# A change to a kernel

A Trainium2 kernel in Tile. Each change is traced through the code before it is run; then its result is given, and at the end why.

## The inputs

From the reference program:

~~~python
D_MODEL = 1024
BATCH = 1
SEQ = 2048
DEPTH = 1
DEC_BATCH = 8
DEC_SEQ = 8
PAST_LEN = 16384
PAGE_SIZE = 128
MIX_W = D_MODEL
CONV_W = MIX_W // 2
RWKV_W = MIX_W - CONV_W
HEAD_DIM = 64
N_HEADS_RWKV = RWKV_W // HEAD_DIM
N_CONV_GROUPS = CONV_W // HEAD_DIM
CONV_K = 3
DECAY_LORA = 64
A_LORA = 64
CONV_COLS = 4 * CONV_W
RWKV_COLS = 4 * RWKV_W + DECAY_LORA + A_LORA
IN_COLS = CONV_COLS + RWKV_COLS
RMS_EPS = 1e-6
GN_EPS = 64e-5
DECAY_SCALE = math.exp(-0.5)
kernel_name = "hybrid_shortconv_rwkv7_decode_step"
_first_inputs = setup_inputs
_narrow_inputs = setup_inputs
_drawn_inputs = setup_inputs
def setup_inputs(seed: int = 0) -> dict:
    key = jax.random.key(seed)
    ks = jax.random.split(key, 24)
    f = jnp.float32
    nrm = lambda i, shape, s: jax.random.normal(ks[i], shape, f) * s
    return {
        "x_prompt": nrm(0, (BATCH, SEQ, D_MODEL), 1.0),
        "x_sample": nrm(1, (DEC_BATCH, DEC_SEQ, D_MODEL), 1.0),
        "state_conv": nrm(2, (DEPTH, DEC_BATCH, CONV_K - 1, CONV_W), 1.0),
        "state_shift": nrm(3, (DEPTH, DEC_BATCH, D_MODEL), 1.0),
        "state_wkv": nrm(4, (DEPTH, DEC_BATCH, N_HEADS_RWKV, HEAD_DIM, HEAD_DIM), 0.5),
        "norm_g": 1.0 + nrm(5, (DEPTH, D_MODEL), 0.02),
        "w_in": nrm(6, (DEPTH, D_MODEL, IN_COLS), D_MODEL ** -0.5),
        "mu_shift": jax.random.uniform(ks[7], (DEPTH, RWKV_COLS), f, 0.0, 1.0),
        "conv_w": nrm(8, (DEPTH, CONV_K, CONV_W), CONV_K ** -0.5),
        "w_dec2": nrm(9, (DEPTH, DECAY_LORA, RWKV_W), 0.1),
        "w0": nrm(10, (DEPTH, RWKV_W), 0.5) + 1.0,
        "w_a2": nrm(11, (DEPTH, A_LORA, RWKV_W), 0.1),
        "a0": nrm(12, (DEPTH, RWKV_W), 0.1),
        "k_k": 0.85 + nrm(13, (DEPTH, RWKV_W), 0.05),
        "k_a": 1.0 + nrm(14, (DEPTH, RWKV_W), 0.05),
        "r_k": nrm(15, (DEPTH, N_HEADS_RWKV, HEAD_DIM), 0.1),
        "lnx_g": 1.0 + nrm(16, (DEPTH, RWKV_W), 0.02),
        "lnx_b": nrm(17, (DEPTH, RWKV_W), 0.02),
        "w_out": nrm(18, (DEPTH, MIX_W, D_MODEL), MIX_W ** -0.5),
        "final_norm_g": 1.0 + nrm(19, (D_MODEL,), 0.02),
    }
def setup_inputs(seed=0):
    import zlib
    import numpy as np
    out = dict(_first_inputs(seed))
    spreads = {}
    factors = {}
    for name, (base, spread) in spreads.items():
        noise = np.random.default_rng([zlib.crc32(name.encode()), seed]).standard_normal(out[name].shape)
        drawn = base * np.exp(spread * noise) if base else spread * noise
        out[name] = __import__('jax').numpy.asarray(drawn.astype(out[name].dtype))
    for name, factor in factors.items():
        out[name] = (out[name] * factor).astype(out[name].dtype)
    return out
def setup_inputs(seed=0):
    out = dict(_narrow_inputs(seed))
    wider = {'k_k': 6.25, 'lnx_g': 10.43, 'lnx_b': 11.02, 'final_norm_g': 3.19}
    for name, times in wider.items():
        mean = out[name].mean()
        out[name] = (mean + times * (out[name] - mean)).astype(out[name].dtype)
    return out
def setup_inputs(seed=0):
    import zlib
    import numpy as np
    out = dict(_drawn_inputs(seed))
    spreads = {}
    factors = {}
    for name, (base, spread) in spreads.items():
        noise = np.random.default_rng([zlib.crc32(name.encode()), seed]).standard_normal(out[name].shape)
        drawn = base * np.exp(spread * noise) if base else spread * noise
        out[name] = __import__('jax').numpy.asarray(drawn.astype(out[name].dtype))
    for name, factor in factors.items():
        out[name] = (out[name] * factor).astype(out[name].dtype)
    return out
~~~

## The kernel

This version passes the check below. Parts that the changes do not touch are left out, as marked.

~~~python
import math
from contextlib import ExitStack
import concourse.bass as bass
import concourse.tile as tile
from concourse import mybir
from concourse._compat import with_exitstack
F32 = mybir.dt.float32
F32R = mybir.dt.float32r
BF16 = mybir.dt.bfloat16
I32 = mybir.dt.int32
AF = mybir.ActivationFunctionType
ALU = mybir.AluOpType
PSUM = bass.MemoryType.PSUM
DRAM = bass.MemoryType.DRAM
D = 1024
CW = 512
HD = 64
KT = D // 128
SEQ = 2048
NB, NS = 8, 8
SAMP = NB * NS
NPAIR = 4
CH = 64
HALF = SEQ // 2
CONV_COLS = 4 * CW
# ... lines 26 to 28 left out
MAGIC = float(0x5F3759DF)
# ... lines 30 to 37 stand in the diff
    import numpy as np
    c = np.zeros((128, NCONST), np.float32)
    m = np.zeros((128, NMASK), np.float32)
    p = np.arange(128)
    s = p % 64
    t = np.arange(64)
    c[:, C_ID:C_ID + 128] = p[:, None] == p[None, :]
# ... lines 45 to 54 stand in the diff
    m[:, C_SCM:C_SCM + 384] = (np.arange(384) % 64 != 0)[None, :]
    m[:, C_SCS:C_SCS + 64] = (t % 8 != 0)[None, :]
    m[:, C_BM:C_BM + 8] = (s[:, None] // 8) == np.arange(8)[None, :]
# ... lines 58 to 60 left out
        self.i, self.cols, self.c0, self.np, self.p0, self.samp = i, cols, c0, np_, p0, samp
        self.o = base + p0
        self.t0 = 0 if samp else self.o
        self.nt = np_ + (SAMP if samp else 0)
        self.ch0 = p0 // CH
        self.nch = np_ // CH
def half_blocks(hf):
    if hf == 0:
        return [Blk(0, 330, 74, 256, 0, True, SAMP), Blk(1, 384, 0, 384, 256, False, SAMP),
                Blk(2, 384, 0, 384, 640, False, SAMP)]
    return [Blk(0, 256, 0, 256, 0, False, 0), Blk(1, 384, 0, 384, 256, False, 0),
            Blk(2, 384, 0, 384, 640, False, 0)]
@with_exitstack
def trunk_kernel(ctx, tc, I, O):
# ... lines 75 to 82 left out
    def T(pool, shape, tag, bufs=1, dt=F32):
        cnt[0] += 1
        return pools[pool].tile(shape, dt, tag=tag, bufs=bufs, name=f"{tag}_{cnt[0]}")
    def PS(shape, tag, bufs):
        cnt[0] += 1
        return psum.tile(shape, F32, tag=tag, bufs=bufs, name=f"{tag}_{cnt[0]}")
    def AX(shape):
        return PS(shape, "ax", 2)
# ... lines 91 to 97 stand in the diff
        eng.scalar_tensor_tensor(out=out, in0=in0, scalar=scalar, in1=in1, op0=op0, op1=op1)
    def tt(out, in0, in1, op):
# ... lines 100 to 105 stand in the diff
    cst = T("const", [128, NCONST], "cst")
    warm = T("small", [128, 1], "ss", 2)
    pool.memset(warm, 0.0)
    act.activation(out=warm, in_=warm, func=AF.Square)
    ident = cst[:, C_ID:C_ID + 128]
    bones = cst[:, C_BONES:C_BONES + 128]
    hsel = cst[:, C_HSEL:C_HSEL + 2]
    msk = T("const", [128, NMASK], "msk", 1, BF16)
    bmask = msk[:, C_BM:C_BM + 8]
# ... lines 115 to 118 left out
    def load_params():
        act.dma_start(out=cst[:, 128:], in_=I["consts"][:, 128:])
# ... lines 121 to 129 stand in the diff
        return prm[:, base + i:base + i + 1]
    omm = T("const", [128, 17], "omm")
    nkk = T("const", [128, 4], "nkk")
    hwa = T("const", [128, 8], "hwa")
    hka = T("const", [128, 4], "hka")
    c0 = T("const", [128, 4], "c0")
    carry = T("const", [128, 17], "carry")
    ucarry = T("const", [128, 4, 2], "ucarry")
# ... lines 138 to 149 left out
    def rsqrt(x, n, rows=128, tag="x"):
# ... lines 151 to 163 left out
    def split(hi, lo, src, eng=dve):
        copy(hi, src)
        eng.tensor_tensor(out=lo, in0=src, in1=hi.bitcast(F32), op=ALU.subtract)
    def xprep(hf):
# ... lines 168 to 172 left out
        xh, xl = [], []
# ... lines 174 to 184 stand in the diff
            xh.append(h)
            xl.append(l)
            rows = []
            if bl.samp:
# ... lines 189 to 196 left out
            for j, (src, n, o) in enumerate(rows):
                xt = staging()[:n]
                sync.dma_start(out=xt, in_=src)
                junk = l[:n, :, o:o + 128]
                if hf == 1:
                    junk = T("ch", [128, KT, 128], "c2", 4, BF16)
# ... lines 203 to 219 left out
            if bl.samp:
# ... lines 221 to 225 left out
                xt = xts.pop(0)
                rows.pop(0)
                pool.dma_start(out=O["shift_s"], in_=xt[7:SAMP:8, :])
                ps = AX([128, KT, SAMP])
# ... lines 230 to 232 left out
            for xt, (_, _, o) in zip(xts, rows):
                for q in range(2):
                    ps = AX([128, 4, 128])
# ... lines 236 to 238 left out
                    split(h[:, q * 4:q * 4 + 4, o:o + 128], l[:, q * 4:q * 4 + 4, o:o + 128], ps)
            if hf == 1 and bl.i == 2:
                act.dma_start(out=O["shift_p"], in_=xts[-1][127:128, :])
        return xh, xl
# ... lines 243 to 252 stand in the diff
        for bl in half_blocks(hf):
            for (wh, wl), (_, evac) in zip(ws, tiles):
                xh, xl = xs[0][bl.i], xs[1][bl.i]
                ps = PS([128, bl.cols], "pj", 2)
                for k in range(KT):
                    mm(ps, wh[:, k, :], xh[:, k, :], start=(k == 0), stop=False)
                    mm(ps, wh[:, k, :], xl[:, k, :], start=False, stop=False)
                    mm(ps, wl[:, k, :], xh[:, k, :], start=False, stop=(k == KT - 1))
                evac(bl, ps)
                yield
    def s9(ap):
        return ap[:, 0:72].rearrange("p (b j) -> p b j", j=9)
# ... lines 265 to 306 stand in the diff
            fn(z[:, bl.o:bl.o + bl.np], lambda ps: ps[:, bl.c0:bl.cols], lambda t: t[:, 0:bl.np])
        def ev_b(bl, ps):
            each(bl, lambda zz, f, _: mul(zz, zz, f(ps)))
        def ev_g(bl, ps):
            def one(zz, f, ft):
                t = ft(tmp())
                act.activation(out=t, in_=f(ps), func=AF.Tanh, scale=0.5)
                stt(t, t, 1.0, f(ps), ALU.add, ALU.mult)
# ... lines 315 to 340 stand in the diff
                stt(s8(out), s9(ps)[:, :, 1:9], om, s9(mb[:, 1:])[:, :, 0:8], ALU.mult, ALU.add)
            po = SAMP if bl.samp else 0
            stt(out[:, po:po + bl.np], ps[:, bl.c0:n], om, mb[:, bl.c0:n], ALU.mult, ALU.add)
# ... lines 344 to 362 stand in the diff
        split(wdh, wdl, ws, pool)
        S.bls = half_blocks(hf)
        def btiles(tag, per, shape=None):
# ... lines 366 to 374 stand in the diff
        W = {}
        def decays(bl):
            w = T("tmp", [128, 390], "W", 2)
            o = 72 if bl.samp else 0
# ... lines 379 to 384 left out
        def parts(bl):
            r = []
            e = 0
            if bl.samp:
                r.append((0, SAMP, slice(0, 1), W[bl.i][1], 8))
# ... lines 390 to 404 stand in the diff
            act.activation(out=cc[:, :nt], in_=ta[:, :nt], func=AF.Identity, scale=hka[:, p:p + 1],
                           bias=c0[:, p:p + 1])
            copy(ta[:, :nt], ta[:, :nt], scale=0.5, bias=0.5)
            for o, n, chs, Wv, j in parts(bl):
                a = o - t0
                m = msk[:, C_SCS:C_SCS + n] if j == 8 else msk[:, C_SCM:C_SCM + n]
                dve.tensor_tensor_scan(out=cum[:, a:a + n], data0=m, data1=td[:, a:a + n], initial=0.0,
                                       op0=ALU.mult, op1=ALU.add)
                act.activation(out=Wv[:, :, 1:j + 1], in_=cum[:, a:a + n].rearrange("p (c j) -> p c j", j=j),
                               func=AF.Exp, scale=-DS)
                if j == 8:
# ... lines 416 to 429 stand in the diff
                    qv = S.Q[hs, cb + bl.ch0:cb + bl.ch0 + bl.nch].rearrange("p (c r) -> p c r", r=2)[:, :, par]
                    dve.tensor_scalar(out=qv, in0=pq[par * 64:par * 64 + 64, 0:h2, h], scalar1=1e-24, scalar2=None,
# ... lines 432 to 438 left out
            stt(ta[:, :nt], kb, pcol(P_KK, p), ta[:, :nt])
            for o, n, chs, Wv, j in parts(bl):
                a = o - t0
# ... lines 442 to 448 stand in the diff
                                       in1=wi[hs, a:a + n].rearrange("p (c j) -> p c j", j=64), op=ALU.mult)
            mul(kb, kb, cc[:, :nt])
# ... lines 451 to 482 stand in the diff
                e = 1
            if bl.nch == 4:
                amat(bl, e, 4)
            else:
                amat(bl, 0, 3)
# ... lines 488 to 524 stand in the diff
        for s in range(n - 1):
            w = min(s // par + 1, cw)
# ... lines 527 to 533 left out
    def store_blocks(S, bl):
# ... lines 535 to 537 left out
        e = 1 if bl.samp else 0
        for h in range(2):
            for b in range(2):
                r = h * 64 + b * 32
                sync.dma_start(out=S.dn[h, b, bl.ch0:bl.ch0 + bl.nch].rearrange("c s t -> s c t"),
                               in_=S.AB[bl.i][r:r + 32, e:e + bl.nch, b * 32:b * 32 + 32])
# ... lines 544 to 550 stand in the diff
            pool.memset(xf[q * 64:q * 64 + 64, q::34], 1.0)
# ... lines 552 to 559 stand in the diff
            xs_ = T("small", [16, 8, 8], "xis", 1)
            pool.memset(xs_, 0.0)
            pool.memset(xs_.rearrange("p c t -> p (c t)")[:, 0::9], 1.0)
            yield from subst(nas, xs_, 8, 1)
            d2 = T("small", [128, 8], "dd", 1)
            sync.dma_start(out=d2, in_=xs_)
            mul(ab.rearrange("p (b t) -> p b t", t=8), d2.unsqueeze(1).to_broadcast([128, 8, 8]),
                bmask.unsqueeze(2).to_broadcast([128, 8, 8]))
        yield from subst(na, x, 32, 2)
        yield
        cnt[0] += 1
        dx = dram.tile([2, 2, 16, 16, 2, 32], F32, tag="dx", bufs=2, name=f"dx_{cnt[0]}")
        for q in range(2):
            sync.dma_start(out=dx[:, :, :, :, q, :].rearrange("h b c s t -> (h b c) s t"), in_=x[q * 64:q * 64 + 64])
        ty = T("pair", [128, 2, 16, 32], "na", 1)
        t1, ys = ty[:, 0], ty[:, 1]
        for bl in S.bls:
            AB, n, c0_ = S.AB[bl.i], bl.nch, bl.ch0
            e = 1 if bl.samp else 0
            for h in range(2):
                for b in range(2):
                    r = h * 64 + b * 32
                    sync.dma_start(out=AB[r:r + 32, e:e + n, b * 32:b * 32 + 32],
                                   in_=dx[h, b, c0_:c0_ + n].rearrange("c s q t -> (s q) c t"))
            dve.transpose(out=t1[:, c0_:c0_ + n, :], in_=AB[:, e:e + n, 0:32])
            py = CX([128, n, 32])
            for c in range(n):
                for h in range(2):
                    a, b = h * 64, h * 64 + 32
                    mm(py[b:b + 32, c, :], AB[a:a + 32, e + c, 32:64], t1[a:a + 32, c0_ + c, :])
            copy(ys[32:64, c0_:c0_ + n], py[32:64])
            dve.tensor_copy(out=ys[96:128, c0_:c0_ + n], in_=py[96:128])
            pt = CX([128, n, 32])
            for c in range(n):
                for h in range(2):
                    a, b = h * 64, h * 64 + 32
                    mm(pt[a:a + 32, c, :], ys[b:b + 32, c0_ + c, :], AB[b:b + 32, e + c, 32:64])
# ... lines 597 to 608 stand in the diff
            pe.transpose(out=pv, in_=S.v[bi][:, o:o + 64], identity=ident)
            copy(sv[64:128, 0, 0, :], pv[:, 0:64])
            copy(sv[0:64, 0, 1, :], pv[:, 64:128])
        else:
            m = n // 2
            pv = CX([128, m, 128])
            for i in range(m):
                pe.transpose(out=pv[:, i, :], in_=S.v[bi][:, o + i * 128:o + i * 128 + 128], identity=ident)
            svv = sv.rearrange("p (i r) h v -> p i r h v", r=2)
            for par in range(2):
# ... lines 619 to 664 stand in the diff
            for g in range(0, bl.nch, 4):
                groups.append((bl, e + g, min(4, bl.nch - g)))
# ... lines 667 to 683 stand in the diff
                    if gi == len(groups) - 1:
# ... lines 685 to 699 stand in the diff
    def sample_chunk(S, chunk, ob):
# ... lines 701 to 707 stand in the diff
        for b in range(8):
            for h, hs in heads():
# ... lines 710 to 731 stand in the diff
        mul(s0, s0, S.wcs.unsqueeze(2).to_broadcast([128, 8, 64]))
        sync.dma_start(out=O["wkv_s"][p], in_=s0)
    def gn_out(S, ob, bl):
        e = 1 if bl.samp else 0
        n = bl.nch + e
        BV, SG = S.bv[bl.i], S.sg[bl.i]
# ... lines 738 to 755 left out
        yo = T("ch", [128, 8 * 64], "c2", 4)[:, :n * 64]
        m2 = bl.nch // 2
        pt = CX([128, m2, 128])
        for i in range(m2):
            pe.transpose(out=pt[:, i, :], in_=ob[:, e + 2 * i:e + 2 * i + 2, :].rearrange("p c v -> p (c v)"),
                         identity=ident)
        yv = yo[:, e * 64:].rearrange("p (i r t) -> p i r t", r=2, t=64)
# ... lines 763 to 775 stand in the diff
        woh, wol = [], []
        for i, (a, n) in enumerate(((0, 2), (2, 3), (5, 3))):
            h = T("xn", [128, n, D], f"xh{i}", 1, F32R)
# ... lines 779 to 785 stand in the diff
                wol.append(l[:, k, :])
        return woh, wol
    def out_tile(woh, wol, frow, ysrc, rows, xsrc, dst):
        yr = T("half", [128, HALF + SAMP], "la1", 1)[:, :D].rearrange("p (k t) -> p k t", k=KT)[:, :, :rows]
        sync.dma_start(out=yr, in_=ysrc.rearrange("(k p) t -> p k t", p=128))
        yh = T("w", [128, KT, 128], "wh", 2, F32R)[:, :, :rows]
# ... lines 792 to 801 stand in the diff
            for k in range(KT):
                mm(ps, yh[:, k, :], woh[k][:, cs], start=(k == 0), stop=False)
                mm(ps, yh[:, k, :], wol[k][:, cs], start=False, stop=False)
# ... lines 805 to 810 left out
        r = rsqrt(s, 1, rows)
        stt(xt, xt, r, frow[:rows])
        act.dma_start(out=dst, in_=xt)
# ... lines 814 to 819 stand in the diff
        hf, p = divmod(s, NPAIR)
        if p == 0:
            la = [T("half", [128, HALF + SAMP], f"la{i}", 1, F32R) for i in range(2)]
            def la_block(bl):
                t = tmp()[:, :bl.nt]
                ts = slice(bl.t0, bl.t0 + bl.nt)
                def after():
                    act.activation(out=t[0:64], in_=t[0:64], func=AF.Tanh)
                    for i, hs in heads():
                        hi, lo = la[i][hs, ts], la[i][64 - 64 * i:128 - 64 * i, ts]
                        copy(hi, t[hs])
                        dve.tensor_tensor(out=lo, in0=t[hs], in1=hi.bitcast(F32), op=ALU.subtract)
# ... lines 832 to 835 left out
        S = Pair(hf, p)
        run(rwkv_pair(S, xs, la))
        if s == 3:
            run(conv_group(xs, hf, p))
            xs = xprep(1)
# ... lines 841 to 847 left out
    for hf in range(2):
        for bl in half_blocks(hf):
# ... lines 850 to 857 left out
def layout(inputs):
    import numpy as np
    def cols(name):
        return np.asarray(inputs[name]).reshape(-1, 128).T
    a = {n: np.asarray(inputs[n]) for n in inputs}
    r = {
# ... lines 864 to 867 left out
        "w_da": np.concatenate([np.tile(a[n][0].reshape(64, NPAIR, 128).transpose(1, 0, 2), (1, 2, 1))
# ... lines 869 to 881 left out
def kernel(**inputs):
# ... lines 883 to 885 left out
    arrays, I, O = {}, {}, {}
    for name, a in layout(inputs).items():
        arrays[f"in_{name}"] = a
        I[name] = nc.dram_tensor(f"in_{name}", a.shape, mybir.dt.from_np(a.dtype), kind="ExternalInput").ap()
    for name, shape in _OUTS:
        O[name] = nc.dram_tensor(f"out_{name}", shape, F32, kind="ExternalOutput").ap()
# ... lines 892 to 900 left out
~~~

## The check

Each version is built for the chip and then run in the instruction-level simulator with its race detector on. The run must end, and the outputs must be finite and agree with the reference within bounds. A version can fail by a data race, a semaphore race, a deadlock, NaN or inf, wrong values, a read of memory that it has not written, or a refusal by the build. The simulator fills memory that was never written with NaN and refuses most reads of bytes that still belong to an earlier tile. Tile gives a tile its slot at its first write; tiles of one tag take their slots in the order in which the code first writes them, while other ready work may be reordered; a deadlock over slots is found when the kernel is built.

## Change 1, to the kernel above

~~~diff
--- before.py
+++ after.py
@@ -30,8 +30,8 @@
 TW = 386
 C_ID, C_BONES, C_HSEL = 0, 128, 256
 NCONST = 258
-C_MASK, C_SMASK, C_SCM, C_SCS, C_BM = 0, 128, 256, 640, 704
-NMASK = 712
+C_MASK, C_SMASK, C_SCM, C_SCS, C_BM = 0, 192, 384, 768, 832
+NMASK = 840
 P_MU, P_KK, P_KA, P_RK, P_LG, P_LB, P_W0, P_A0, P_CW = 0, 17, 21, 25, 29, 33, 37, 41, 45
 NPRM = 57
 def constants():
@@ -45,10 +45,9 @@
     strict = (s[:, None] < t[None, :])
     incl = (s[:, None] <= t[None, :])
     same = (s[:, None] // 8 == t[None, :] // 8)
-    m[:, C_MASK:C_MASK + 64] = strict
-    m[:, C_MASK + 64:C_MASK + 128] = incl
-    m[:, C_SMASK:C_SMASK + 64] = strict & same
-    m[:, C_SMASK + 64:C_SMASK + 128] = incl & same
+    for i, w in enumerate((strict, incl, strict)):
+        m[:, C_MASK + i * 64:C_MASK + i * 64 + 64] = w
+        m[:, C_SMASK + i * 64:C_SMASK + i * 64 + 64] = w & same
     c[:, C_BONES:C_BONES + 128] = (p[:, None] // 64) == (p[None, :] // 64)
     c[:, C_HSEL] = p < 64
     c[:, C_HSEL + 1] = p >= 64
@@ -91,7 +90,7 @@
     def CX(shape):
         return PS(shape, "cx", 1)
     def tmp():
-        return T("tmp", [128, TW], "t", 7)
+        return T("tmp", [128, TW], "t", 4)
     def copy(out, in_, scale=1.0, bias=0.0):
         act.activation(out=out, in_=in_, func=AF.Copy, scale=scale, bias=bias)
     def stt(out, in0, scalar, in1, op0=ALU.mult, op1=ALU.mult, eng=dve):
@@ -100,6 +99,10 @@
         dve.tensor_tensor(out=out, in0=in0, in1=in1, op=op)
     def mul(out, in0, in1):
         tt(out, in0, in1, ALU.mult)
+    def heads():
+        return ((0, slice(0, 64)), (1, slice(64, 128)))
+    def other(h):
+        return slice(64 - 64 * h, 128 - 64 * h)
     def mm(out, lhsT, rhs, start=True, stop=True):
         pe.matmul(out, lhsT=lhsT, rhs=rhs, start=start, stop=stop)
     yd = [[dram.tile([D, bl.nt], F32, name=f"yd{hf}{bl.i}") for bl in half_blocks(hf)] for hf in range(2)]
@@ -121,9 +124,9 @@
         act.dma_start(out=prm, in_=I["params"])
         act.dma_start(out=stc, in_=I["state_conv"])
     def load_masks():
-        for q in range(2):
-            m = slice(q * NMASK // 2, (q + 1) * NMASK // 2)
-            t = tmp()[:, :NMASK // 2]
+        for q in range(3):
+            m = slice(q * NMASK // 3, (q + 1) * NMASK // 3)
+            t = tmp()[:, :NMASK // 3]
             act.dma_start(out=t, in_=I["masks"][:, m])
             pool.tensor_copy(out=msk[:, m], in_=t)
     def pcol(base, i):
@@ -174,11 +177,11 @@
         stage = [0]
         def staging():
             stage[0] += 1
-            if stage[0] % 6 == 5:
+            if stage[0] % 6 == 3 or stage[0] % 6 == 0 and hf == 1:
                 return T("half", [128, HALF + SAMP], "la1", 1)[:, :D]
-            if stage[0] % 6 == 0 and hf == 0:
+            if stage[0] % 6 == 0:
                 return T("pair", [128, 32, 32], "na", 1).rearrange("p a b -> p (a b)")
-            return T("half", [128, 1108], "hp", 4)[:, :D]
+            return T("half", [128, 1108], "hp", 2)[:, :D]
         for bl in half_blocks(hf):
             h = T("xn", [128, KT, bl.cols], f"xh{bl.i}", 1, F32R)
             l = T("xn", [128, KT, bl.cols], f"xl{bl.i}", 1, F32R)
@@ -243,10 +246,10 @@
     def load_w(src):
         wh = T("w", [128, KT, 128], "wh", 2, F32R)
         wl = T("w", [128, KT, 128], "wl", 2, F32R)
-        for q in range(2):
-            wr = T("w", [128, 4, 128], "wr", 2)
-            sync.dma_start(out=wr, in_=src[:, q * 4:q * 4 + 4, :])
-            split(wh[:, q * 4:q * 4 + 4, :], wl[:, q * 4:q * 4 + 4, :], wr, pool)
+        for k in (slice(0, 3), slice(3, 6), slice(6, 8)):
+            raw = T("w", [128, 3, 128], "wr", 2)[:, :k.stop - k.start, :]
+            sync.dma_start(out=raw, in_=src[:, k, :])
+            split(wh[:, k, :], wl[:, k, :], raw, pool)
         return wh, wl
     def project(xs, hf, *tiles):
         ws = [load_w(I["w_in"][col // 128]) for col, _ in tiles]
@@ -265,42 +268,41 @@
     def s8(ap):
         return ap[:, 0:64].rearrange("p (b j) -> p b j", j=8)
     def conv_group(xs, hf, g):
-        sp = 80 if hf == 0 else 0
-        u = T("half", [128, 1108], "hp", 4)
-        z = T("half", [128, 1108], "hp", 4)
-        us = u[:, 0:80].rearrange("p (b j) -> p b j", j=10)
-        up = u[:, sp:sp + 2 + HALF]
+        z = T("half", [128, 1108], "hp", 2)
+        U = {}
         def ev_h(bl, ps):
+            u = tmp()
+            sp = 80 if bl.samp else 0
+            us = u[:, 0:80].rearrange("p (b j) -> p b j", j=10)
+            up = u[:, sp:sp + 2 + bl.np]
+            U[bl.i] = us, up
             if bl.samp:
                 copy(us[:, :, 2:10], s9(ps)[:, :, 1:9])
                 copy(us[:, :, 0:2], stc[:, g, :].rearrange("p (b j) -> p b j", j=2))
-            if bl.i == 0:
-                copy(up[:, 0:2], ucarry[:, g, :])
-            copy(up[:, 2 + bl.p0:2 + bl.p0 + bl.np], ps[:, bl.c0:bl.cols])
+            copy(up[:, 0:2], ucarry[:, g, :])
+            copy(up[:, 2:], ps[:, bl.c0:bl.cols])
         def ev_c(bl, ps):
+            us, up = U[bl.i]
             if bl.samp:
                 mul(us[:, :, 2:10], us[:, :, 2:10], s9(ps)[:, :, 1:9])
-                for b in range(1):
-                    zs = s8(z)
-                    copy(zs, us[:, :, 0:8], scale=pcol(P_CW, g))
-                    stt(zs, us[:, :, 1:9], pcol(P_CW, 4 + g), zs, ALU.mult, ALU.add)
-                    stt(zs, us[:, :, 2:10], pcol(P_CW, 8 + g), zs, ALU.mult, ALU.add)
+                zs = s8(z)
+                copy(zs, us[:, :, 0:8], scale=pcol(P_CW, g))
+                stt(zs, us[:, :, 1:9], pcol(P_CW, 4 + g), zs, ALU.mult, ALU.add)
+                stt(zs, us[:, :, 2:10], pcol(P_CW, 8 + g), zs, ALU.mult, ALU.add)
                 cs = T("small", [128, 8, 2], "csv")
                 copy(cs, us[:, :, 8:10])
                 act.dma_start(out=O["conv_s"][:, g, :], in_=cs.rearrange("p b j -> p (b j)"))
-            a, n = bl.p0, bl.np
-            cur = up[:, 2 + a:2 + a + n]
-            mul(cur, cur, ps[:, bl.c0:bl.cols])
+            n = bl.np
+            mul(up[:, 2:], up[:, 2:], ps[:, bl.c0:bl.cols])
+            copy(ucarry[:, g, :], up[:, n:n + 2])
             zp = z[:, bl.o:bl.o + n]
-            copy(zp, up[:, a:a + n], scale=pcol(P_CW, g))
+            copy(zp, up[:, 0:n], scale=pcol(P_CW, g))
             for j in (1, 2):
                 t = tmp()[:, 0:n]
-                copy(t, up[:, a + j:a + j + n], scale=pcol(P_CW, 4 * j + g))
+                copy(t, up[:, j:j + n], scale=pcol(P_CW, 4 * j + g))
                 pool.tensor_tensor(out=zp, in0=zp, in1=t, op=ALU.add)
-            if bl.i == 2:
-                copy(ucarry[:, g, :], up[:, HALF:HALF + 2])
-                if hf == 1:
-                    act.dma_start(out=O["conv_p"][:, g, :], in_=ucarry[:, g, :])
+            if bl.i == 2 and hf == 1:
+                act.dma_start(out=O["conv_p"][:, g, :], in_=ucarry[:, g, :])
         def each(bl, fn):
             if bl.samp:
                 fn(s8(z), lambda ps: s9(ps)[:, :, 1:9], lambda t: s8(t))
@@ -315,26 +317,16 @@
                 mul(zz, zz, t)
             each(bl, one)
             sync.dma_start(out=yd[hf][bl.i][g * 128:(g + 1) * 128, :], in_=z[:, bl.t0:bl.t0 + bl.nt])
-        yield from project(xs, hf, (g * 128, ev_h))
-        yield from project(xs, hf, (2 * CW + g * 128, ev_c))
-        yield from project(xs, hf, (CW + g * 128, ev_b))
-        yield from project(xs, hf, (3 * CW + g * 128, ev_g))
+        yield from project(xs, hf, (g * 128, ev_h), (2 * CW + g * 128, ev_c))
+        yield from project(xs, hf, (CW + g * 128, ev_b), (3 * CW + g * 128, ev_g))
     def shifter(hf, i, dst):
-        state = {}
         def ev(bl, ps):
-            mb = state.pop("mb", None)
-            if mb is None:
-                mb = tmp()
-                if hf == 1:
-                    copy(mb[:, 0:1], carry[:, i:i + 1])
+            mb = tmp()
+            if not bl.samp:
+                copy(mb[:, 0:1], carry[:, i:i + 1])
             n = bl.cols
             copy(mb[:, 1:1 + n], ps, scale=pcol(P_MU, i))
-            if bl.i < 2:
-                nx = tmp()
-                state["mb"] = nx
-                copy(nx[:, 0:1], ps[:, n - 1:n], scale=pcol(P_MU, i))
-            elif hf == 0:
-                copy(carry[:, i:i + 1], mb[:, n:n + 1])
+            copy(carry[:, i:i + 1], mb[:, n:n + 1])
             om = omm[:, i:i + 1]
             out, after = dst(bl)
             if bl.samp:
@@ -344,19 +336,29 @@
             if after is not None:
                 after()
         return ev
+    LP, GP, ABP = [[], []], [[], []], []
+    for i, mx in enumerate((5, 6, 6)):
+        for h in range(2):
+            LP[h].append(T("pair", [128, mx, 128], f"L{h}{i}"))
+            GP[h].append(T("pair", [128, mx, 128], f"G{h}{i}"))
+        ABP.append(T("pair", [128, mx + 1, 64], f"AB{i}"))
+    XD = [T("pair", [128, 128], f"xd{i}") for i in range(2)]
+    def clear_blocks():
+        for i in range(3):
+            pool.memset(ABP[i], 0.0)
+            for h, hs in heads():
+                pool.memset(GP[h][i][other(h), :, other(h)], 0.0)
+        for t in XD:
+            pool.memset(t, 0.0)
     class Pair:
         def __init__(self, hf, p):
             self.hf, self.p = hf, p
-    def heads():
-        return ((0, slice(0, 64)), (1, slice(64, 128)))
     def rwkv_pair(S, xs, la):
         hf, p = S.hf, S.p
         S.stored = lambda bl: store_blocks(S, bl)
         samp = hf == 0
         S.cb = 1 if samp else 0
         cb = S.cb
-        k = T("half", [128, 1108], "hp", 4)
-        rr = T("half", [128, 1108], "hp", 4)
         ws = tmp()[:, 0:256]
         sync.dma_start(out=ws, in_=I["w_da"][p])
         wdh, wdl = (T("pair", [128, 256], n, 1, F32R) for n in ("wdh", "wdl"))
@@ -366,9 +368,8 @@
             return [T("pair", [128, per * mx], f"{tag}{i}", 1) if shape is None else
                     T("pair", [128, mx] + shape, f"{tag}{i}", 1) for i, mx in enumerate((5, 6, 6))]
         S.v, S.sg, S.bv = (btiles(t, 64) for t in ("v", "sg", "bv"))
-        S.L = [btiles(f"L{h}", 0, [128]) for h in range(2)]
-        S.AB = btiles("AB", 0, [128])
-        S.bk = btiles("bk", 0, [2, 64])
+        S.L, S.G, S.AB = LP, GP, ABP
+        S.bk = {}
         S.Q = T("small", [128, 17], "Q", 2)
         S.wc = T("small", [128, 16], "wc", 2)
         S.wcs = T("small", [128, 8], "wcs", 2) if samp else None
@@ -390,15 +391,24 @@
                 e = 1
             r.append((bl.o, bl.np, slice(e, e + bl.nch), W[bl.i][0], 64))
             return r
-        def after_k(bl):
+        def after_k(bl, kb):
             t0, nt = bl.t0, bl.nt
+            kb = kb[:, :nt]
+            S.bk[bl.i] = T("pair", [128, 6, 2, 64], "bk", 2)
             pd, pa = AX([128, nt]), AX([128, nt])
             for ps, cs, l in ((pd, slice(0, 128), la[0]), (pa, slice(128, 256), la[1])):
                 mm(ps, wdh[:, cs], l[:, t0:t0 + nt], start=True, stop=False)
                 mm(ps, wdl[:, cs], l[:, t0:t0 + nt], start=False, stop=True)
             decays(bl)
-            td, ta, cum, wi, cc, sq = tmp(), tmp(), tmp(), tmp(), tmp(), tmp()
-            kb = k[:, t0:t0 + nt]
+            sq, td, ta = (T("tmp", [128, TW], n, 1) for n in ("sq", "td", "ta"))
+            cc, cum = sq, td
+            act.activation(out=sq[:, :nt], in_=kb, func=AF.Square, scale=pcol(P_KK, p))
+            pq = AX([128, 4, 2])
+            for j in range(bl.nch // 2):
+                a = (SAMP if bl.samp else 0) + j * 128
+                mm(pq[:, j, :], sq[:, a:a + 128], hsel)
+            if bl.samp:
+                mm(pq[0:64, 3, :], sq[:, 0:64], hsel)
             act.activation(out=td[:, :nt], in_=pd, func=AF.Tanh, scale=0.5, bias=hwa[:, p:p + 1])
             copy(td[:, :nt], td[:, :nt], scale=0.5, bias=0.5)
             act.activation(out=ta[:, :nt], in_=pa, func=AF.Tanh, scale=0.5, bias=hwa[:, 4 + p:5 + p])
@@ -416,14 +426,8 @@
                     copy(S.wcs, Wv[:, :, j])
                 else:
                     copy(S.wc[:, bl.ch0:bl.ch0 + bl.nch], Wv[:, :, j])
+            wi = cum
             act.activation(out=wi[:, :nt], in_=cum[:, :nt], func=AF.Exp, scale=DS)
-            act.activation(out=sq[:, :nt], in_=kb, func=AF.Square, scale=pcol(P_KK, p))
-            pq = AX([128, 4, 2])
-            for j in range(bl.nch // 2):
-                a = (SAMP if bl.samp else 0) + j * 128
-                mm(pq[:, j, :], sq[:, a:a + 128], hsel)
-            if bl.samp:
-                mm(pq[0:64, 3, :], sq[:, 0:64], hsel)
             h2 = bl.nch // 2
             for h, hs in heads():
                 for par in range(2):
@@ -442,7 +446,7 @@
                 lo = S.L[0][bl.i][:, chs, 0:64]
                 if j == 8:
                     lo = lo.rearrange("p c (b j) -> p (c b) j", j=8)
-                stt(lo, k[:, o:o + n].rearrange("p (c j) -> p c j", j=j), nkk[:, p:p + 1], Wv[:, :, 0:j])
+                stt(lo, kb[:, a:a + n].rearrange("p (c j) -> p c j", j=j), nkk[:, p:p + 1], Wv[:, :, 0:j])
                 for h, hs in heads():
                     pool.tensor_tensor(out=S.bk[bl.i][hs, chs, h, :],
                                        in0=ta[hs, a:a + n].rearrange("p (c j) -> p c j", j=64),
@@ -451,32 +455,45 @@
             for o, n, chs, Wv, j in parts(bl):
                 a = o - t0
                 for h, hs in heads():
-                    mul(S.bk[bl.i][hs, chs, 1 - h, :], k[hs, o:o + n].rearrange("p (c j) -> p c j", j=64),
+                    mul(S.bk[bl.i][hs, chs, 1 - h, :], kb[hs, a:a + n].rearrange("p (c j) -> p c j", j=64),
                         wi[hs, a:a + n].rearrange("p (c j) -> p c j", j=64))
         def amat(bl, ca, n, smask=False):
             c0_ = C_SMASK if smask else C_MASK
-            L, AB, bk = [S.L[h][bl.i] for h in range(2)], S.AB[bl.i], S.bk[bl.i]
-            for h, hs in heads():
-                pa = AX([128, n, 128])
-                for i in range(n):
-                    mm(pa[:, i, :], bk[hs, ca + i].rearrange("p a t -> p (a t)"), L[h][hs, ca + i, :])
-                os_ = slice(64, 128) if h == 0 else slice(0, 64)
-                for rows, dst in ((hs, AB), (os_, L[h])):
-                    m = msk[rows, c0_:c0_ + 128].unsqueeze(1).to_broadcast([64, n, 128])
-                    mul(dst[rows, ca:ca + n, :], pa[rows], m)
-            ab = AB[:, ca:ca + n, 0:64]
+            L, G, AB, bk = [S.L[h][bl.i] for h in range(2)], [S.G[h][bl.i] for h in range(2)], S.AB[bl.i], S.bk[bl.i]
+            pas = [AX([128, n, 128]) for h in range(2)]
+            for i in range(n):
+                for h, hs in heads():
+                    mm(pas[h][:, i, :], bk[hs, ca + i].rearrange("p a t -> p (a t)"), L[h][hs, ca + i, :])
+            def m(rows, o, w):
+                return msk[rows, c0_ + o:c0_ + o + w].unsqueeze(1).to_broadcast([64, n, w])
+            cs = slice(ca, ca + n)
             q0 = ca if bl.samp else cb + bl.ch0 + ca
+            for h, hs in heads():
+                mul(AB[hs, cs, :], pas[h][hs, :, hs], m(hs, 0, 64))
+            ab = AB[:, cs, :]
             pool.tensor_tensor(out=ab, in0=ab, in1=S.Q[:, q0:q0 + n].unsqueeze(2).to_broadcast([128, n, 64]), op=ALU.mult)
-        def after_r(bl):
+            pb = CX([128, n, 128])
+            for i in range(n):
+                pe.transpose(out=pb[:, i, :], in_=bk[:, ca + i].rearrange("p a t -> p (a t)"), identity=ident)
+            for h, hs in heads():
+                copy(G[h][:, cs, hs], pb[:, :, hs])
+            for h, hs in heads():
+                mul(L[h][other(h), cs, :], pas[h][other(h)], m(other(h), 64 * h, 128))
+                mul(G[h][hs, cs, other(h)], pas[h][hs, :, other(h)], m(hs, 64, 64))
+        def after_r(bl, kb, rr):
             t0, nt = bl.t0, bl.nt
             for o, n, chs, Wv, j in parts(bl):
                 lo = S.L[0][bl.i][:, chs, 64:128]
                 if j == 8:
                     lo = lo.rearrange("p c (b j) -> p (c b) j", j=8)
-                mul(lo, rr[:, o:o + n].rearrange("p (c j) -> p c j", j=j), Wv[:, :, 1:j + 1])
-                copy(S.L[1][bl.i][64:128, chs, :], S.L[0][bl.i][64:128, chs, :])
-            rb = rr[:, t0:t0 + nt]
-            stt(rb, rb, pcol(P_RK, p), k[:, t0:t0 + nt])
+                mul(lo, rr[:, o - t0:o - t0 + n].rearrange("p (c j) -> p c j", j=j), Wv[:, :, 1:j + 1])
+                copy(S.L[1][bl.i][64:128, chs, 64:128], S.L[0][bl.i][64:128, chs, 0:64])
+                copy(S.L[1][bl.i][64:128, chs, 0:64], S.L[0][bl.i][64:128, chs, 64:128])
+            rb = rr[:, :nt]
+            stt(rb, rb, pcol(P_RK, p), kb[:, :nt])
+            pb = AX([128, nt])
+            mm(pb, bones, rb)
+            copy(S.bv[bl.i][:, :nt], pb)
             e = 0
             if bl.samp:
                 amat(bl, 0, 1, True)
@@ -488,37 +505,27 @@
                 amat(bl, 3, 3)
             S.stored(bl)
         def after_v(bl):
-            t0, nt = bl.t0, bl.nt
-            pb = AX([128, nt])
-            mm(pb, bones, rr[:, t0:t0 + nt])
-            mul(S.bv[bl.i][:, :nt], pb, S.v[bl.i][:, :nt])
+            bv = S.bv[bl.i][:, :bl.nt]
+            pool.tensor_tensor(out=bv, in0=bv, in1=S.v[bl.i][:, :bl.nt], op=ALU.mult)
         def after_g(bl, g):
             nt = bl.nt
             t = tmp()
             act.activation(out=t[:, :nt], in_=g[:, :nt], func=AF.Tanh, scale=0.5)
             stt(S.sg[bl.i][:, :nt], t[:, :nt], 1.0, g[:, :nt], ALU.add, ALU.mult)
-        def to(tile_, after=None):
-            return lambda bl: (tile_[:, bl.t0:bl.t0 + bl.nt], (lambda: after(bl)) if after else None)
-        def to_tmp(after):
+        kr = {}
+        def to_tmp(key, after=None):
             def f(bl):
-                t = tmp()
-                return t, lambda: after(bl, t)
+                t = kr[key] = tmp() if key == "g" else T("tmp", [128, TW], "kr", 3)
+                return t, (lambda: after(bl, t)) if after else None
             return f
-        yield from project(xs, hf, (CONV_COLS + CW + p * 128, shifter(hf, 4 + p, to(k))))
-        yield from project(xs, hf, (CONV_COLS + p * 128, shifter(hf, p, to(rr))))
-        vg = project(xs, hf, (CONV_COLS + 2 * CW + p * 128, shifter(hf, 8 + p, lambda bl: (S.v[bl.i], None))),
-                     (CONV_COLS + 3 * CW + 128 + p * 128, shifter(hf, 13 + p, to_tmp(after_g))))
-        bls = half_blocks(hf)
-        next(vg)
-        for bl in bls:
-            next(vg)
-            if bl.i < 2:
-                next(vg)
-            after_k(bl)
-            after_r(bl)
-            after_v(bl)
-            yield
-        yield from vg
+        def after_kr(bl, r):
+            after_k(bl, kr["k"])
+            after_r(bl, kr["k"], r)
+        yield from project(xs, hf, (CONV_COLS + CW + p * 128, shifter(hf, 4 + p, to_tmp("k"))),
+                           (CONV_COLS + p * 128, shifter(hf, p, to_tmp("r", after_kr))))
+        yield from project(xs, hf, (CONV_COLS + 2 * CW + p * 128,
+                                    shifter(hf, 8 + p, lambda bl: (S.v[bl.i], lambda: after_v(bl)))),
+                           (CONV_COLS + 3 * CW + 128 + p * 128, shifter(hf, 13 + p, to_tmp("g", after_g))))
     def subst(na, x, n, par):
         rows = na.shape[0]
         cw = x.shape[1]
@@ -544,7 +551,7 @@
     def inverse(S):
         cb = S.cb
         na = T("pair", [128, 32, 32], "na", 1)
-        x = T("pair", [128, 16, 32], "xi", 1)
+        x = T("ch", [128, 16, 32], "c2", 4)
         pool.memset(x, 0.0)
         xf = x.rearrange("p c t -> p (c t)")
         for q in range(2):
@@ -552,8 +559,8 @@
         for q in range(2):
             sync.dma_start(out=na[q * 64:q * 64 + 64], in_=S.dn.rearrange("h b c s t -> (h b c) s t"))
         if cb:
-            ab = S.AB[0][:, 0, 0:64]
             dd = T("small", [128, 8], "dd", 1)
+            ab = S.AB[0][:, 0, :]
             dve.tensor_reduce(out=dd, in_=ab.rearrange("p (b t) -> p t b", t=8), axis=mybir.AxisListType.X, op=ALU.add)
             nas = T("small", [16, 8, 8], "nas", 1)
             sync.dma_start(out=nas, in_=dd)
@@ -597,12 +604,7 @@
             copy(AB[0:32, e:e + n, 32:64], pt[0:32])
             dve.tensor_copy(out=AB[64:96, e:e + n, 32:64], in_=pt[64:96])
     def group_tiles(S, bi, ca, n):
-        bt = T("ch", [128, 4, 128], "bt", 2)
         sv = T("ch", [128, 4, 2, 64], "sv", 2)
-        pb = CX([128, 4, 128])
-        for i in range(n):
-            pe.transpose(out=pb[:, i, :], in_=S.bk[bi][:, ca + i].rearrange("p a t -> p (a t)"), identity=ident)
-        copy(bt[:, 0:n, :], pb[:, 0:n, :])
         o = ca * 64
         if n == 1:
             pv = CX([64, 128])
@@ -619,46 +621,35 @@
                 rows = slice(par * 64, par * 64 + 64)
                 copy(svv[64:128, 0:m, par, 0, :], pv[rows, :, 0:64])
                 copy(svv[0:64, 0:m, par, 1, :], pv[rows, :, 64:128])
-        return bt, sv
+        return sv
     def chain_banks():
-        return PS([128, 4, 64], "ca", 1), PS([128, 2, 64], "cb", 1)
+        return [PS([128, 2, 4, 64], f"ch{h}", 1) for h in range(2)] + [PS([128, 4, 128], "cu", 1)]
     def wkv(S):
         hf, p, cb = S.hf, S.p, S.cb
-        def chunk(bi, c, q, wc, bt, sv, i, po, nxt, pc, sample=None):
-            L, AB = [S.L[h][bi] for h in range(2)], S.AB[bi]
-            px, pu, pm = pc[0][:, 2 * (i % 2)], pc[0][:, 2 * (i % 2) + 1], pc[1][:, i % 2]
-            for h, hs in heads():
-                mm(px[hs], L[h][:, c, 0:64], sv[:, i, h, :])
-            for h, hs in heads():
-                mm(po[hs], L[h][:, c, 64:128], sv[:, i, h, :], start=True, stop=False)
-            xs_ = T("ch", [128, 64], "xs", 2)
+        def chunk(bi, c, q, wc, sv, i, nxt, pc, sample=None):
+            for h, hs in heads():
+                mm(pc[h][:, 0, i, :], S.L[h][bi][:, c, :], sv[:, i, h, :])
+            xd = XD[i % 2]
+            if sample is None:
+                tS = T("ch", [128, 64], "tS", 2)
+                for h, hs in heads():
+                    pool.tensor_scalar(out=tS[hs], in0=sv[hs, i, h, :], scalar1=S.wc[hs, wc:wc + 1], scalar2=None,
+                                       op0=ALU.mult)
+                dve.tensor_copy(out=xd[0:64, 0:64], in_=pc[0][0:64, 0, i, :])
+                copy(xd[64:128, 64:128], pc[1][64:128, 0, i, :])
+            else:
+                for h, hs in heads():
+                    tt(xd[hs, hs], pc[h][hs, 0, i, :], sample[hs], ALU.add)
+            pu = pc[2][:, i, :]
+            mm(pu, S.AB[bi][:, c:c + 2, :].rearrange("p c t -> p (c t)"), xd)
+            dve.tensor_scalar(out=sv[0:64, i, 0, :], in0=pu[0:64, 0:64], scalar1=S.Q[0:64, q:q + 1], scalar2=None,
+                              op0=ALU.mult)
+            copy(sv[64:128, i, 1, :], pu[0:64, 64:128], scale=S.Q[64:128, q:q + 1])
+            for h, hs in heads():
+                mm(pc[h][:, 1, i, :], S.G[h][bi][:, c, :], sv[:, i, h, :])
             if sample is None:
                 for h, hs in heads():
-                    vs = slice(64, 128) if h == 0 else slice(0, 64)
-                    mm(pm[hs], bt[vs, i, hs], sv[vs, i, h, :], start=True, stop=False)
-                dve.tensor_copy(out=xs_, in_=px)
-                tS = T("ch", [128, 64], "tS", 2)
-                for h, hs in heads():
-                    copy(tS[hs], sv[hs, i, h, :], scale=S.wc[hs, wc:wc + 1])
-            else:
-                tt(xs_, px, sample, ALU.add)
-            for h, hs in heads():
-                mm(pu[hs], AB[hs, c, 0:64], xs_[hs])
-            if sample is None:
-                u = T("ch", [128, 64], "u", 2)
-                dve.tensor_scalar(out=u, in0=pu, scalar1=S.Q[:, q:q + 1], scalar2=None, op0=ALU.mult)
-                for h, hs in heads():
-                    mm(pm[hs], bt[hs, i, hs], u[hs], start=False, stop=True)
-                for h, hs in heads():
-                    stt(nxt(h)[hs], pm[hs], S.wc[hs, wc:wc + 1], tS[hs], ALU.mult, ALU.add)
-                us = (u, u)
-            else:
-                us = (sv[:, i, 0, :], sv[:, i, 1, :])
-                for h, hs in heads():
-                    dve.tensor_scalar(out=us[h][hs], in0=pu[hs], scalar1=S.Q[hs, q:q + 1], scalar2=None,
-                                      op0=ALU.mult)
-            for h, hs in heads():
-                mm(po[hs], AB[hs, c, 64:128], us[h][hs], start=False, stop=True)
+                    stt(nxt(h)[hs], pc[h][hs, 1, i, :], S.wc[hs, wc:wc + 1], tS[hs], ALU.mult, ALU.add)
         groups = []
         for bl in S.bls:
             e = 1 if bl.samp else 0
@@ -667,17 +658,14 @@
         ob = T("ch", [128, 6, 64], "c2", 4)
         if cb:
             sample_chunk(S, chunk, ob)
-        bt, sv = group_tiles(S, 0, groups[0][1], groups[0][2])
+        sv = group_tiles(S, 0, groups[0][1], groups[0][2])
         for h, hs in heads():
             pool.tensor_copy(out=sv[hs, 0, h, :], in_=sst[p][hs])
-        po = None
         for gi, (bl, ca, n) in enumerate(groups):
             e = 1 if bl.samp else 0
-            if ca == e:
-                po = PS([128, bl.nch, 64], "oo", 1)
-                if bl.i:
-                    ob = T("ch", [128, 6, 64], "c2", 4)
-            nbt, nsv = bt, sv
+            if ca == e and bl.i:
+                ob = T("ch", [128, 6, 64], "c2", 4)
+            nsv = sv
             pc = chain_banks()
             for i in range(n):
                 if i == n - 1:
@@ -685,15 +673,19 @@
                         nxt = lambda h: sst[p]
                     else:
                         g = groups[gi + 1]
-                        nbt, nsv = group_tiles(S, g[0].i, g[1], g[2])
+                        nsv = group_tiles(S, g[0].i, g[1], g[2])
                         nxt = lambda h, t=nsv: t[:, 0, h, :]
                 else:
                     nxt = lambda h, t=sv, j=i + 1: t[:, j, h, :]
                 c = ca + i - e
-                chunk(bl.i, ca + i, cb + bl.ch0 + c, bl.ch0 + c, bt, sv, i, po[:, c], nxt, pc)
-            bt, sv = nbt, nsv
+                chunk(bl.i, ca + i, cb + bl.ch0 + c, bl.ch0 + c, sv, i, nxt, pc)
+            for h, hs in heads():
+                os_ = other(h)
+                o_ = ob[os_, ca:ca + n, :]
+                copy(o_, pc[h][os_, 0, 0:n, :])
+                tt(o_, pc[h][os_, 1, 0:n, :], o_, ALU.add)
+            sv = nsv
             if ca - e + n == bl.nch:
-                copy(ob[:, e:e + bl.nch, :], po)
                 gn_out(S, ob, bl)
         if hf == 1:
             sync.dma_start(out=O["wkv_p"][p], in_=sst[p])
@@ -701,7 +693,7 @@
         p = S.p
         s0 = T("ch", [128, 8, 64], "c2", 4)[:, :8]
         act.dma_start(out=s0, in_=I["state_wkv"][p])
-        bt, sv = group_tiles(S, 0, 0, 1)
+        sv = group_tiles(S, 0, 0, 1)
         pool.memset(sv[0:64, 0, 0, :], 0.0)
         pool.memset(sv[64:128, 0, 1, :], 0.0)
         pp_ = CX([128, 8, 2, 8])
@@ -710,22 +702,26 @@
                 mm(pp_[hs, b], s0[hs, b, :], S.L[h][0][hs, 0, :].rearrange("p (a t) -> p a t", a=2)[:, :, b * 8:b * 8 + 8])
         pts = T("ch", [128, 8, 64], "c2", 4)[:, :2]
         for a in range(2):
-            copy(pts[:, a, :].rearrange("p (b j) -> p b j", j=8), pp_[:, :, a, :])
+            for h, hs in heads():
+                copy(pts[hs, a, :].rearrange("p (b j) -> p b j", j=8), pp_[hs, :, a ^ h, :])
         pt = CX([128, 128])
         pe.transpose(out=pt, in_=pts.rearrange("p a t -> p (a t)"), identity=ident)
         xo = T("ch", [128, 8, 64], "c2", 4)[:, :2]
-        for a in range(2):
-            for h, hs in heads():
-                copy(xo[hs, a, :], pt[a * 64:a * 64 + 64, hs])
-        po = PS([128, 1, 64], "oo", 1)
-        chunk(0, 0, 0, None, bt, sv, 0, po[:, 0], None, chain_banks(), sample=xo[:, 0, :])
-        tt(ob[:, 0, :], po[:, 0], xo[:, 1, :], ALU.add)
+        for h, hs in heads():
+            copy(xo[hs, 0, :], pt[0:64, hs])
+            copy(xo[other(h), 1, :], pt[64:128, hs])
+        pc = chain_banks()
+        chunk(0, 0, 0, None, sv, 0, None, pc, sample=xo[:, 0, :])
+        for h, hs in heads():
+            os_ = other(h)
+            tt(xo[os_, 1, :], pc[h][os_, 0, 0, :], xo[os_, 1, :], ALU.add)
+            tt(ob[os_, 0, :], pc[h][os_, 1, 0, :], xo[os_, 1, :], ALU.add)
         zm = T("ch", [128, 8, 64], "c2", 4)[:, :8]
         pm = CX([128, 8, 64])
         for h, hs in heads():
             mul(zm, sv[:, 0, h, :].unsqueeze(1).to_broadcast([128, 8, 64]),
                 bmask.unsqueeze(2).to_broadcast([128, 8, 64]))
-            mm(pm[hs], bt[:, 0, hs], zm)
+            mm(pm[hs], S.G[h][0][:, 0, hs], zm)
             if h == 0:
                 zm = T("ch", [128, 8, 64], "c2", 4)[:, :8]
         tt(s0, pm, s0, ALU.add)
@@ -763,13 +759,13 @@
         bvv = BV[:, e * 64:n * 64].rearrange("p (i r t) -> p i r t", r=2, t=64)
         for h, hs in heads():
             for par in range(2):
-                stt(yv[hs, :, par, :], pt[par * 64:par * 64 + 64, :, hs], pcol(P_LG, p)[hs], bvv[hs, :, par, :],
+                stt(yv[hs, :, par, :], pt[par * 64:par * 64 + 64, :, other(h)], pcol(P_LG, p)[hs], bvv[hs, :, par, :],
                     ALU.mult, ALU.add)
         if e:
             pt = CX([64, 128])
             pe.transpose(out=pt, in_=ob[:, 0, :], identity=ident)
             for h, hs in heads():
-                stt(yo[hs, 0:64], pt[:, hs], pcol(P_LG, p)[hs], BV[hs, 0:64], ALU.mult, ALU.add)
+                stt(yo[hs, 0:64], pt[:, other(h)], pcol(P_LG, p)[hs], BV[hs, 0:64], ALU.mult, ALU.add)
         stt(yo, yo, pcol(P_LB, p), SG[:, :n * 64], ALU.add, ALU.mult)
         sync.dma_start(out=yd[S.hf][bl.i][CW + p * 128:CW + (p + 1) * 128, :], in_=yo)
     def out_weights():
@@ -779,7 +775,7 @@
             l = T("xn", [128, n, D], f"xl{i}", 1, F32R)
             for k in range(n):
                 kk = a + k
-                wr = T("half", [128, 1108], "hp", 4)[:, :D]
+                wr = T("half", [128, 1108], "hp", 2)[:, :D]
                 sync.dma_start(out=wr, in_=I["w_out"][kk * 128:(kk + 1) * 128, :])
                 split(h[:, k, :], l[:, k, :], wr, pool if k % 2 else dve)
                 woh.append(h[:, k, :])
@@ -792,10 +788,10 @@
         yl = T("w", [128, KT, 128], "wl", 2, F32R)[:, :, :rows]
         copy(yh, yr, scale=0.5)
         stt(yl, yr, 0.5, yh.bitcast(F32), ALU.mult, ALU.subtract)
-        xt = T("half", [128, 1108], "hp", 4)[:, :D][:rows]
+        xt = T("half", [128, 1108], "hp", 2)[:, :D][:rows]
         sync.dma_start(out=xt, in_=xsrc)
         ss = T("small", [128, 2], "ss2", 2)[:rows]
-        junk = T("w", [128, D], "wr", 2, BF16)[:rows]
+        junk = T("ch", [128, D], "c2", 4, BF16)[:rows]
         for q in range(2):
             ps = PS([128, 512], "pj", 2)[:rows]
             cs = slice(q * 512, (q + 1) * 512)
@@ -814,6 +810,7 @@
     def run(gen):
         for _ in gen:
             pass
+    clear_blocks()
     xs = xprep(0)
     derive()
     for s in range(8):
~~~

### Trace

1. The hunks, in order.
- Constants: `NMASK = 840`, masks become strict|incl|strict, three 64-column parts each.
- `tmp()`: tag "t" goes from 7 slots to 4. `heads` moves up and `other` is new. `load_masks` uses three pieces.
- `staging`: "hp" goes from 4 slots to 2, with another rotation over "la1"/"na". `load_w`: "wr" [128,3,128], three pieces.
- `conv_group`: a per-block `u` in "t", `ucarry` on every block, paired projections.
- `shifter`: `carry` on every block.
- `LP, GP, ABP, XD` are persistent, with `clear_blocks`.
- `rwkv_pair`: tags "sq", "td", "ta", "kr", and "bk" with two slots; `amat` builds L, G and AB.
- `inverse`: `x` moves to tag "c2".
- `group_tiles` loses `bt`. PSUM tags become "ch0", "ch1", "cu".
- `chunk`, `wkv`, `sample_chunk`, `gn_out`: each head's output is on the other head's rows. `out_tile`: junk goes to "c2".

2. Masks. 840/3 = 280, which fits a 386-wide tile; the pieces are 0:280, 280:560, 560:840. C_MASK covers 0:192, C_SMASK 192:384, C_SCM 384:768, C_SCS 768:832, C_BM 832:840. Nothing overlaps, and 840 is filled exactly.

3. Staging slots. For hf 0, each block has three row tiles: the sample tile plus 256/128 = 2, then 384/128 = 3, then 3. Stages 1,2 use hp and 3 uses la1; 4,5 use hp and 6 uses na; 7,8 use hp and 9 uses la1. For hf 1 the blocks have 2, 3 and 3: 1,2 hp; 3 la1, 4,5 hp; 6 la1, 7,8 hp. No block holds more than two hp and one la1. The la1 of stage 3 is last read by block 1's transposes, before stage 6 is needed. In `s == 3`, `xprep(1)` follows `rwkv_pair` and `conv_group`, so the earlier la tile can drain. Closed.

4. Convolution. `project` evaluates h and then c for each block, so `U[bl.i]` exists when `ev_c` reads it. Widths: 80+2+256 = 338 and 2+384 = 386, equal to TW. `copy(up[:, 0:2], ucarry[:, g, :])` ran before for block 0 of hf 0, so the initial value is already needed by the passing code; its line is left out. After the product, `copy(ucarry[:, g, :], up[:, n:n + 2])` stores the last two products, which the next block's first two columns need. Live "t" tiles: `u` plus at most two taps, within 4.

5. Shifter. Block 0 of hf 0 does not write `mb[:,0]`. Is it read? `s9(mb[:, 1:])` starts at column 1 and the other read at `bl.c0` = 74, so no. Each block stores `mb[:, n:n + 1]`, already scaled by mu, and the next block copies it unscaled. hf 1 block 0 gets hf 0 block 2's value. Closed.

6. `after_k` has three AX tiles with two slots: `pd`, `pa`, then `pq` before the two Tanh reads. Can this cycle? `pq`'s first write waits for the release of `pd`. The reader of `pd` is `act.activation(out=td...)`, which needs `td` and nothing from `pq`; `td` and `sq` are freed by the earlier block's DVE and GpSimd reads. The wait is one-way, so there is no cycle.

7. Aliases `cc, cum = sq, td` and `wi = cum`. `cc` is written after the `hsel` matmuls read `sq`, a tracked WAR. The scan runs in place, element by element. `Wv` takes exp(-cum) in the parts loop before `wi` overwrites cum. `mul(kb, kb, cc)` comes after the Square and after `stt(lo, kb...)`, so the norm uses the unmodified k. "kr" order is k0,r0,k1,r1,k2,r2 with at most two live of three. Block-local offsets `a = o - t0` match `out[:, po:...]`: 64 for the sample block, otherwise 0.

8. `amat` layout. L[0] has kappa in columns 0:64 and r in 64:128; L[1] rows 64:128 have r first, then kappa, by the two copies, which precede `amat` overwriting L[0] rows 64:128. So kappa sits in columns `hs` and r in `other(h)`. `bk[hs, chs, h]` is b and `1 - h` is k; thus `pas[h]` rows `hs` come from b and rows `other(h)` from k. AB = b·kappa strict: offset 0. L's other rows, h=0: offset 0, strict|incl; h=1: offset 64, incl|strict. Both match the column order. G rows `hs`, columns `other(h)` use incl at offset 64. G columns `hs` are transposed bk, with b on rows `hs` and k on the others. The remaining quadrant, [other, other], is set to zero by `clear_blocks` and never written again. All four quadrants are defined.

9. PSUM. Banks: ax 2, cx 1, pj 2, ch0, ch1, cu = 8. [128,2,4,64] and [128,4,128] are 2 KiB each. Every chain matmul is start and stop together, so the clearing of has_written bits over a whole bank, which the Trainium skill's PSUM page states, leaves no open sum to damage. Different-engine accesses to one bank are serialized by Tile. The two row tiles in `amat` write different banks, `pas[0]` and `pas[1]`.

10. `chunk`. Product 0 gives x on rows `hs` and the r part on the others. `xd` is block diagonal; its off-diagonals stay zero from the memset. `AB[:, c:c + 2, :]` reads one extra chunk: is it ever unwritten? ABP has mx+1 chunks, all memset; the last real c is mx-1, so mx is legal and finite. The extra columns only fill `pu` rows 64:128, which nobody reads. `pu[0:64, 0:64]` is head 0 and `[0:64, 64:128]` head 1.

11. u overwrites the state rows of `sv` after product 0 and after `tS` read them; both are tracked WARs. Rows of u (0:64 for head 0, 64:128 for head 1) match the b rows of G. ACT reads `pu[0:64]`, scales by `S.Q[64:128]` and writes rows 64:128. Q's rows 64:128 hold head 1 per token, so values are right. Is a scale pointer on other partitions than the input legal? The Trainium skill gives `[128,1]` pointers for ACTIVATE but does not say their start must equal the input's. This stays a small build risk. GpSimd's `tS` reads SBUF only.

12. Outputs. `pc[h][os_, 0]` plus `pc[h][os_, 1]` go to `ob[os_]`, read before the next group's first write into the single ch slots. `gn_out` reads transposed columns `other(h)`. Lines 738–755 are left out.

13. Sample chunk. `a ^ h` restores kappa at a=0 for both heads; `xo[other(h), 1]` puts r on the output rows; the state rows of `sv` are zeroed. c2 first writes: s0, pts, xo, ob, zm, zm. The first zm takes pts's slot; xo's last read precedes the second. Four suffice. `x` of `inverse` is released by its own DMA to `dx`, independent of later c2 tiles.

14. Space, bytes per partition. hp -8864, t -4632, new tmp tags +9264, AB -3584, G +17408, bk -2560, XD +1024, xi -2048, bt -4096, xs and u -1024, wr -1024, masks +256. Sum +120, nearly neutral. The total cannot be formed from the printed lines.

15. Weighing. No certain fault was met. The riskiest new read is `AB[:, c:c + 2, :]`, closed by `pool.memset(ABP[i], 0.0)` over mx+1 chunks. The remaining doubts are the pointer partition in step 11, the unseen users of the four-slot "t", and about 120 bytes of growth. The forecast is a pass.

Verdict before the run: it passes the check (chance of passing: 77 in 100).

### Result

The version passed the check. It also gave the right result on a Trainium2 chip.

## Why change 1 passed

A near version deadlocked:

~~~text
DeadlockException: Deadlock detected!
Tile hp_38_152 (needed by I-153, InstDMACopy from kernel.py::203) is waiting for a slot of tag 'hp' of pool 'half' (bufs=2); all of that tag's slots are held by hp_36_146, hp_37_149.
Tile W_174_942 (needed by I-943, InstMemset from kernel.py::380) is waiting for a slot of tag 'W' of pool 'tmp' (bufs=2); all of that tag's slots are held by W_127_616, W_151_785.
Tile xis_541_3202 (needed by I-3203, InstMemset from kernel.py::568) is waiting for a slot of tag 'xis' of pool 'small' (bufs=1); all of that tag's slots are held by xis_220_1265.
[cut]
~~~

From that version to this one (the hunks that bear on the fault; 19 others are left out):

~~~diff
--- before.py
+++ after.py
@@ -179,7 +178,7 @@
         def staging():
             stage[0] += 1
-            if stage[0] % 6 == 5:
+            if stage[0] % 6 == 3 or stage[0] % 6 == 0 and hf == 1:
                 return T("half", [128, HALF + SAMP], "la1", 1)[:, :D]
-            if stage[0] % 6 == 0 and hf == 0:
+            if stage[0] % 6 == 0:
                 return T("pair", [128, 32, 32], "na", 1).rearrange("p a b -> p (a b)")
             return T("half", [128, 1108], "hp", 2)[:, :D]
~~~

`staging` is where this could most easily have broken. "hp" falls from four slots to two, and `xprep` allocates the row tiles of a whole block before `for xt, (_, _, o) in zip(xts, rows):` transposes them. With two slots, a block may hold at most two "hp" tiles.

The new test, `if stage[0] % 6 == 3 or stage[0] % 6 == 0 and hf == 1`, and the "na" test after it together send one tile in each three to "la1" or "na". In the first half the blocks take stages 1 to 3, 4 to 6 and 7 to 9. In the second they take 1 to 2, 3 to 5 and 6 to 8. Each block then holds exactly two "hp" tiles.

The near version had `"hp", 2` but still tested `stage[0] % 6 == 5`. In the first half, stages 1, 2 and 3 all took "hp". The message agrees: `hp_38_152` waits while `hp_36_146` and `hp_37_149` hold both slots. The shared counter gives them consecutive numbers, 36 to 38, so no `xh`, `xl` or `AX` tile was made between them: they are three tiles of one block, and block 0 is the first with three. The two holders are released only by code after the third load. Since Tile may reorder ready work, that code must also wait, directly or not, on the third tile; lines 203 to 219, which may show why, are left out.

The old kernel used the same test safely because "hp" had four slots. The "W" and "xis" waits are likely downstream. Later code alone does not make a deadlock: in step 6 `pq` waits for a slot that only a Tanh coded after it releases, and this version passed. It is a deadlock when the releasing work itself waits, directly or not, on the tile that lacks a slot.

The trace in hindsight. The forecast was right. Step 3 decided it: it listed the stages block by block for both halves and found that "No block holds more than two hp and one la1", the count that the near version breaks. Step 14's sum recounts to +120 bytes, and step 9's eight PSUM banks recount too. The pass and the chip result settle step 11's doubt for this kernel: `S.Q[64:128, q:q + 1]` with input `pu[0:64, 64:128]` built and gave the right values. They also settle step 14's open space total for the build. Steps 4 and 12 noted left-out lines, and step 3 relied on the left-out appending to `xts`.

To carry over. When a change cuts a tag's `bufs`, count block by block, in each half, how many tiles of that tag are first written before the code that releases the first. If that count exceeds the new `bufs`, change the routing that spreads tiles over other tags together with the slot count, or release tiles earlier.
